# A change to a kernel

A Trainium2 kernel in raw Bass. Each change is traced through the code before it is run; then its result is given, and at the end why.

## The inputs

From the reference program:

~~~python
D_MODEL = 1024
BATCH = 1
SEQ = 512
DEPTH = 1
GLA_HEADS = 4
GLA_KEY_DIM = D_MODEL // 2
GLA_VALUE_DIM = D_MODEL
GLA_HEAD_K = GLA_KEY_DIM // GLA_HEADS
GLA_HEAD_V = GLA_VALUE_DIM // GLA_HEADS
GATE_RANK = 16
GATE_NORMALIZER = 16.0
CHUNK = 64
POOL_GROUPS = 4
POOL_WIDTH = D_MODEL // 2
POOL_GROUP_W = POOL_WIDTH // POOL_GROUPS
POOL_OUT_GROUP_W = D_MODEL // POOL_GROUPS
POOL_WINDOWS = (2, 4, 8, 16)
N_BRANCHES = 2
D_FF = -(-8 * D_MODEL // (3 * 256)) * 256
IN_WIDTH = 2 * GLA_KEY_DIM + 2 * GLA_VALUE_DIM + 2 * GATE_RANK + POOL_WIDTH + N_BRANCHES * D_MODEL
EPS = 1e-6
ATTN_HEADS = 8
ATTN_HEAD_DIM = 64
ATTN_WIDTH = ATTN_HEADS * ATTN_HEAD_DIM
DILATED_PATTERNS = ((128, 1), (512, 4), (2048, 16))
ATTN_BLOCK = 128
N_BUCKETS = 32
MAX_DISTANCE = 2048
NEG_INF = -1e30
HGRN_HEADS = 8
HGRN_KEY_DIM = 128
HGRN_VAL_DIM = 128
HGRN_FDIM = HGRN_HEADS * HGRN_KEY_DIM
HGRN_WIDTH = HGRN_HEADS * HGRN_VAL_DIM
HGRN_CHUNK = 64
_drawn_inputs = setup_inputs
def setup_inputs(seed=0):
    out = dict(first_inputs(seed))
    for name, value in second_inputs(seed + 1).items():
        if name != "x":
            out[name + "_2"] = value
    return out
def setup_inputs(seed=0):
    import zlib
    import numpy as np
    out = dict(_drawn_inputs(seed))
    spreads = {}
    factors = {'b_decay_fwd': 5.754,
     'b_decay_bwd': 5.541,
     'gla_norm': 3.584,
     'b_ada_2': 3.353,
     'norm_g_2': 2.896,
     'hgrn_onorm_g_2': 4.064,
     'hgrn_lb_2': 5.58}
    for name, (base, spread) in spreads.items():
        noise = np.random.default_rng([zlib.crc32(name.encode()), seed]).standard_normal(out[name].shape)
        drawn = base * np.exp(spread * noise) if base else spread * noise
        out[name] = __import__('jax').numpy.asarray(drawn.astype(out[name].dtype))
    for name, factor in factors.items():
        out[name] = (out[name] * factor).astype(out[name].dtype)
    return out
~~~

## The kernel

This version passes the check below. Parts that the changes do not touch are left out, as marked.

~~~python
import concourse.bass as bass
from concourse import mybir
from contextlib import ExitStack
import math
import numpy as np
P = 128
DM = 1024
L = 512
KT = DM // P
TT = L // P
GLA_HEADS, DK, DV, CHUNK = 4, 128, 256, 64
NCH = L // CHUNK
RANK = 16
LR = 2 * RANK
POOL_WINDOWS = (2, 4, 8, 16)
NG = len(POOL_WINDOWS)
PAD = 8
D_FF = 2816
FT = D_FF // P
A_HEADS, AE = 8, 64
Q_ORDER = (3, 0, 2, 1)
AW = A_HEADS * AE
H_HEADS = 8
N_BUCKETS, MAX_DISTANCE = 32, 2048
PATTERNS = ((128, 1), (512, 4), (2048, 16))
NEG_INF = -1e30
EPS = 1e-6
# ... lines 28 to 33 stand in the diff
C_GA = C_U + 512
C_GB = C_GA + DM
D_QA, D_KA, D_VA, D_ZA = 0, 512, 1024, 1536
D_QB, D_FB, D_IB, D_ZB = 2048, 3072, 4096, 5120
D_GA, D_GB = 6144, 7168
R_NM, R_GN, R_PS, R_NF, R_BF, R_BB, R_NG2, R_ADA = 0, 8, 16, 24, 32, 36, 40, 48
R_LB0, R_LB1, R_NFIN, R_C, R_ON, R_FG = 72, 80, 88, 96, 104, 105
U_LR, U_HEAD, U_C, U_POOL, U_BR, U_OUT = 0, 1, 17, 23, 24, 28
U_FIN, U_FOUT, U_ATT, U_HG, U_G2 = 32, 54, 70, 78, 94
U_BA, U_BB, U_OUT2, U_END = 102, 104, 108, 112
def first_tile(u):
    if u == 0:
        return 0
    if u <= U_POOL:
        return 2 * u - 1
    if u <= U_FOUT:
        return 53 + 2 * (u - U_BR)
    if u <= U_ATT:
        return 113 + (u - U_FOUT)
    if u <= U_BA:
        return 129 + 2 * (u - U_ATT)
    if u == U_BA + 1:
        return 197
    return 201 + 2 * (u - U_BB)
def shape_constants():
    f = np.float32
# ... lines 60 to 69 stand in the diff
        for c in range(PAD):
            for side, pos in ((0, c), (1, L - PAD + c)):
                lo, hi = max(pos - w // 2, 0), min(pos + w - w // 2, L)
                edge[g, side * PAD + c] = 1.0 / (hi - lo)
    dist = np.arange(BW) - (P - 1)
    n = np.maximum(dist, 0).astype(f)
    exact = N_BUCKETS // 2
    large = exact + (np.log(np.maximum(n, f(1)) / f(exact)) / f(np.log(MAX_DISTANCE / exact))
                     * f(N_BUCKETS - exact)).astype(np.int32)
    bucket = np.where(dist < exact, np.maximum(dist, 0), np.minimum(large, N_BUCKETS - 1))
    count = np.zeros(BW, np.int64)
    for window, dil in PATTERNS:
        count += (dist >= 0) & (dist <= window) & (dist % dil == 0)
    hot = np.zeros((N_BUCKETS + 1, BW), f)
    hot[bucket, np.arange(BW)] = count > 0
    hot[N_BUCKETS] = np.where(count > 0, np.log(np.maximum(count, 1)), NEG_INF)
    return {"ident": ident, "masks": masks, "edge": edge, "hot": hot}
def build(nc, inp, out):
    f32, f32r, u8 = mybir.dt.float32, mybir.dt.float32r, mybir.dt.uint8
# ... lines 89 to 91 left out
    BASE = (nc.sbuf_base + 31) // 32 * 32
    def at(name, kb, shape, dt=f32):
        return nc.alloc_sbuf_tensor_at(name, shape, dt, offset=BASE + int(kb * KB))
    raw = at("raw", 0, [P, 2, 16 * P])
    whi = at("whi", 16, [P, 2, 16 * P], f32r)
    wlo = at("wlo", 32, [P, 2, 16 * P], f32r)
    hhi = at("hhi", 48, [P, KT, L], f32r)
    hlo = at("hlo", 64, [P, KT, L], f32r)
    xres = at("xres", 80, [P, KT, L])
    sig_ga = at("sig_ga", 80, [P, KT, L])
    S0 = 96
    ident = at("ident", S0, [P, P])
    mean_dm = at("mean_dm", S0 + .5, [P, P])
# ... lines 105 to 111 stand in the diff
    eps_col = at("eps", S0 + 3.375, [P, 1])
    eps2_col = at("eps2", S0 + 3.46875, [P, 1])
    one_col = at("one_col", S0 + 3.40625, [P, 1])
    edge = at("edge", S0 + 3.5, [P, NG, 2 * PAD])
    amax = at("amax", S0 + 3.75, [P, 2, TT])
    xss, xrs = amax[:, 0, :], amax[:, 1, :]
    aden = at("aden", S0 + 4, [P, 2, TT])
    dec = at("dec", S0 + 4.25, [P, 2, NCH])
    gfac = at("gfac", S0 + 4.25, [P, 2, 2, NCH])
    relb = at("relb", S0 + 4.375, [P, A_HEADS])
    bdec = at("bdec", S0 + 4.40625, [P, 2, TT])
    tick = at("tick", S0 + 3.4375, [1, 8])
    A0 = 101.5
    mid_col = small[:, 0:8]
    silu_c = small[:, 8:16]
    g2_col = small[:, 16:24]
    xnat = at("xnat", A0 + 16, [P, TT, DM])
    grow = at("grow", A0 + 33, [KT, P])
# ... lines 130 to 136 stand in the diff
    nrs = at("nrs", A0 + 104.25, [P, L])
    nht = at("nht", A0 + 8, [P, 2, L])
    b_all = at("b_all", A0, [P, 8, L])
    o_all = at("o_all", A0 + 16, [P, KT, L])
    wlr = at("wlr", A0 + 58, [P, KT, LR])
    lrT = at("lrT", A0 + 44, [P, L])
    gq, gk = at("gq", A0 + 32, [P, L]), at("gk", A0 + 34, [P, L])
    lt = at("lt", A0 + 46, [P, 2, 2, L])
    gv = at("gv", A0 + 36, [P, TT, DV])
    gr = at("gr", A0 + 54, [P, 2, L])
    qe, ke = at("qe", A0 + 58, [P, 2, L]), at("ke", A0 + 62, [P, 2, L])
    kd = at("kd", A0 + 66, [P, 2, L])
    ex = at("ex", A0 + 70, [P, 3, L])
# ... lines 150 to 182 left out
    hq, hf = at("hq", A0 + 56, [P, L]), at("hf", A0 + 58, [P, L])
    hi_, hz = at("hi_", A0 + 60, [P, L]), at("hz", A0 + 62, [P, L])
    hk, hb = at("hk", A0 + 64, [P, L]), at("hb", A0 + 66, [P, L])
    hw = at("hw", A0 + 68, [P, LEVELS, L])
    hqe, hkd = at("hqe", A0 + 82, [P, L]), at("hkd", A0 + 84, [P, L])
    hkT = at("hkT", A0 + 86, [P, TT, P])
    hit = at("hit", A0 + 88, [P, TT, P])
    hsc = at("hsc", A0 + 90, [P, TT, P])
# ... lines 191 to 201 left out
    with ctx:
        acc = [ctx.enter_context(nc.psum_tensor(f"acc{b}", [P, L], f32)) for b in range(4)]
        M = [ctx.enter_context(nc.psum_tensor(f"mid{b}", [P, L], f32)) for b in range(4)]
        def sem(name):
            return ctx.enter_context(nc.semaphore(name))
        s_acc_free = [sem(f"acc_free{b}") for b in range(4)]
# ... lines 208 to 266 left out
        s_h_cp = sem("h_cp")
# ... lines 268 to 275 left out
        s_h_mask = sem("h_mask")
# ... lines 277 to 280 left out
        s_h_score = sem("h_score")
# ... lines 282 to 285 left out
        s_h_w = sem("h_w")
# ... lines 287 to 291 left out
        s_kv = sem("kv")
# ... lines 293 to 300 left out
        s_mask_src = sem("mask_src")
        s_masks = sem("masks")
# ... lines 303 to 402 left out
        def pe_part(bank, slot, j, k0, k1):
            for k in range(k0, k1):
                ws = slice(k * 2 * P + j * P, k * 2 * P + (j + 1) * P)
                nc.tensor.matmul(acc[bank][:, :], whi[:, slot, ws], hhi[:, k, :], start=(k == 0), stop=False)
                nc.tensor.matmul(acc[bank][:, :], whi[:, slot, ws], hlo[:, k, :], start=False, stop=False)
                last = nc.tensor.matmul(acc[bank][:, :], wlo[:, slot, ws], hhi[:, k, :], start=False,
                                        stop=(k == KT - 1))
            if k1 == KT:
                last.then_inc(s_acc_full, 1)
        def pe_values(bank, slot, pair, xh, xl):
            for t in (2 * pair, 2 * pair + 1):
                o = acc[bank][:, (t % 2) * DV:(t % 2 + 1) * DV]
                for k in range(KT):
                    h, lo = whi[:, slot, k * DV:(k + 1) * DV], wlo[:, slot, k * DV:(k + 1) * DV]
                    xs = slice(t * P, (t + 1) * P)
# ... lines 418 to 425 left out
        def TL(u0, c, per=0, i=0):
            t = first_tile(u0) + c
            if isinstance(i, int):
                t += per * i
                return t % 4, t + 1, t // 4
            return t % 4, t + 1 + i * per, t // 4 + i * (per // 4)
        def moved(u0, c, per=0, i=0):
            b, _, free = TL(u0, c, per, i)
            return s_acc_free[b], free + 1
# ... lines 435 to 450 left out
        def _(sp):
# ... lines 452 to 493 left out
            sp.wait_ge(*moved(U_OUT, KT - 1))
# ... lines 495 to 500 left out
            def ffn_out_load(i, j):
                u, half = U_FOUT + j + i * 4, FT // 2
                raw_free(sp, u)
                src = w_fout[(j % 2) * half * P:(j % 2 + 1) * half * P, :]
                sp.dma_start(rawk(j % 2, half, P), kview(src, i * 256 + (j // 2) * P, P))\
# ... lines 506 to 524 left out
            with sp.Fori(0, H_HEADS) as h:
                load_pair(U_HG + h * 2, 0, w_in2, D_QB + h * P, D_FB + h * P)
                load_pair(U_HG + 1 + h * 2, 1, w_in2, D_IB + h * P, D_ZB + h * P)
# ... lines 528 to 543 left out
        def _(act):
# ... lines 545 to 583 left out
            b, full, _ = TL(U_LR, 0)
            act.wait_ge(s_acc_full, full)
            A(lrT[:, :], acc[b][:, :], ACT.Copy).then_inc(s_acc_free[b], 1)
# ... lines 587 to 594 left out
            def head_evict_qk(h):
                for c, dst, sc in ((0, gq, DK ** -0.5), (1, gk, 1.0)):
                    b, full, _ = TL(U_HEAD, c, 8, h)
# ... lines 598 to 600 left out
                    A(dst[:, :], acc[b][:, :], ACT.Copy, scale=sc).then_inc(s_acc_free[b], 1)
# ... lines 602 to 619 left out
            def head_evict_ga(h):
                for c in range(2):
                    b, full, _ = TL(U_HEAD, 2 + c, 8, h)
                    act.wait_ge(s_acc_full, full)
                    A(cols(sig_ga, h * 2 + c), acc[b][:, :], ACT.Sigmoid).then_inc(s_acc_free[b], 1)
            def head_evict_v(h):
                for c in range(2):
                    b, full, _ = TL(U_HEAD, 4 + c, 8, h)
                    act.wait_ge(s_acc_full, full)
                    act.wait_ge(s_bias_out, 16)
                    A(gv[:, 2 * c:2 * c + 2, :].rearrange("p t v -> p (t v)"), acc[b][:, :], ACT.Copy)\
                        .then_inc(s_acc_free[b], 1)
            def head_evict_r(h):
                for c in range(2):
                    b, full, _ = TL(U_HEAD, 6 + c, 8, h)
# ... lines 635 to 690 left out
            for j in range(2):
                split_hi(act, U_C + j + 1, (j + 1) % 2)
                for c in range(2):
                    b, full, _ = TL(U_C, 2 * j + c)
                    act.wait_ge(s_acc_full, full)
                    act.wait_ge(s_upad_zero, 1)
                    A(upad[:, 2 * j + c, PAD:PAD + L], acc[b][:, :], ACT.Copy).then_inc(s_acc_free[b], 1)
                if j == 0:
                    gla_kdT(g)
            for j in range(4):
# ... lines 701 to 718 left out
                for c in range(2):
                    b, full, _ = TL(U_C, 4 + 2 * j + c)
                    act.wait_ge(s_acc_full, full)
                    act.wait_ge(s_der, 6 * GLA_HEADS)
                    A(gbm[:, 2 * j + c, :], acc[b][:, :], ACT.Sigmoid).then_inc(s_acc_free[b], 1)
# ... lines 724 to 730 left out
            for j in range(4):
# ... lines 732 to 735 left out
                for k in (2 * j, 2 * j + 1):
                    act.wait_ge(*moved(U_OUT, k))
# ... lines 738 to 743 left out
            def ffn_tile(i, j):
                act.wait_ge(s_f_norm, i * 2 + j + 1)
                A(fsg[:, j, :], fsg[:, j, :], ACT.Sigmoid).then_inc(s_f_sig, 1)
                bu, _, free = TL(U_FIN, 2 * j + 1, 4, i)
                act.wait_ge(s_acc_free[bu], free + 1)
# ... lines 749 to 792 left out
            def att_copy(i, c, dst, scale=1.0):
                b, full, _ = TL(U_ATT, c, 4, i)
                act.wait_ge(s_acc_full, full)
                A(dst[:, :], acc[b][:, :], ACT.Copy, scale=scale).then_inc(s_acc_free[b], 1)
            def att_evict0(i, first=False):
# ... lines 798 to 801 left out
            def att_evict1(i):
# ... lines 803 to 805 left out
                b, full, _ = TL(U_ATT, 3, 4, i)
# ... lines 807 to 847 left out
                att_iteration(i)
            def hg_split(h, j):
                v = U_HG + 1 + j
                split_hi(act, v + h * 2, v % 2, lin=first_tile(v - 1) + h * 4)
            def hg_evict_f(h):
                b, full, _ = TL(U_HG, 1, 4, h)
                act.wait_ge(s_acc_full, full)
                if later(h):
                    act.wait_ge(s_h_fg, h)
                A(hf[:, :], acc[b][:, :], ACT.Sigmoid).then_inc(s_acc_free[b], 1)
            def hg_evict_q(h):
                b, full, _ = TL(U_HG, 0, 4, h)
                act.wait_ge(s_acc_full, full)
# ... lines 861 to 867 stand in the diff
                act.wait_ge(s_acc_full, full)
                if not later(g):
                    act.wait_ge(s_av_tr, A_HEADS // 2)
                A(hi_[:, :], acc[b][:, :], ACT.Copy).then_inc(s_acc_free[b], 1)
            def hg_evict_z(g):
                b, full, _ = TL(U_HG, 3, 4, g)
                act.wait_ge(s_acc_full, full)
                if later(g):
                    act.wait_ge(s_h_out, g + 1)
                else:
                    act.wait_ge(s_a_out, A_HEADS // 2 + 1)
                A(hz[:, :], acc[b][:, :], ACT.Sigmoid).then_inc(s_hz_sig, 1)
            def hg_factors(g, last):
                nc.scalar.preload_act_table_set(LN_EXP)
                act.wait_ge(*moved(U_HG, 1, 4, g))
# ... lines 883 to 897 left out
                for lev in range(LEVELS):
                    act.wait_ge(s_h_df, g * 8 + 2 + lev)
                    A(hw[:, lev, :], hw[:, lev, :], ACT.Exp).then_inc(s_h_lex, 1)
# ... lines 901 to 904 left out
            def hg_copies(g):
                act.wait_ge(s_h_itr, g + 1)
                A(hit[:, :, :].rearrange("p t v -> p (t v)"), M[0][:, :], ACT.Copy).then_inc(s_h_cp, 1)
                act.wait_ge(s_h_ktr, g + 1)
                A(hkT[:, :, :].rearrange("p t k -> p (t k)"), M[1][:, :], ACT.Copy).then_inc(s_h_cp, 1)
# ... lines 910 to 924 left out
            def gate_evict(k):
                b, full, _ = TL(U_G2, k)
                act.wait_ge(s_acc_full, full)
                A((sga if k < KT else sgb)[:, k % KT, :], acc[b][:, :], ACT.Sigmoid).then_inc(s_acc_free[b], 1)
# ... lines 929 to 971 left out
            def out_tile(k):
                act.wait_ge(*moved(U_OUT2, k))
# ... lines 974 to 991 left out
        def _(dve):
            V = nc.vector
            def hold(a=0):
                V.memset(tick[:, a * 6:a * 6 + 1], 0.0)
# ... lines 996 to 1015 left out
            def norm_split(n, g, rs=nrs, shift=False):
# ... lines 1017 to 1024 left out
                for k in range(KT):
                    if k > 1:
                        dve.wait_ge(s_norm_lo, nth(n + 1) + k - 1)
                    V.scalar_tensor_tensor(nht[:, k % 2, :], xres[:, k, :], g(k), rs[:, :], ALU.mult, ALU.mult)\
# ... lines 1029 to 1070 left out
            def gla_derive(h):
                dve.wait_ge(*moved(U_HEAD, 0, 8, h))
                dve.wait_ge(*moved(U_HEAD, 1, 8, h))
                dve.wait_ge(s_b_ready, 8)
                for d in range(2):
                    b = cols(b_all, h + 4 * d).rearrange("p (n c) -> p n c", c=CHUNK)
                    e = CHUNK - 1 if d == 0 else 0
                    last = b[:, :, e:e + 1].to_broadcast([P, NCH, CHUNK])
# ... lines 1079 to 1088 left out
                for d in range(2):
                    dve.wait_ge(s_gdec, h * 4 + 2 * d + 2)
                    for out, src, c, done in ((qi, qe, 0, h * 6 + 3 * d + 1), (kf, kd, 1, h * 6 + 3 * d + 3)):
                        dve.wait_ge(s_der, done)
                        V.tensor_tensor(out[:, d, :].rearrange("p (n c) -> p n c", c=CHUNK),
                                        src[:, d, :].rearrange("p (n c) -> p n c", c=CHUNK),
                                        gfac[:, d, c, :].rearrange("p (n o) -> p n o", o=1)
                                        .to_broadcast([P, NCH, CHUNK]), ALU.mult).then_inc(s_gfac, 1)
                    V.tensor_tensor(bdec[:, d, :], gfac[:, d, 0, 1 - d::2], gfac[:, d, 1, d::2], ALU.mult)\
                        .then_inc(s_gfac, 1)
            def head_r(h):
                for c in range(2):
                    b, _, _ = TL(U_HEAD, 6 + c, 8, h)
                    dve.wait_ge(s_r_sig, h * 2 + c + 1)
                    V.tensor_tensor(gr[:, c, :], gr[:, c, :], acc[b][:, :], ALU.mult).then_inc(s_acc_free[b], 1)
            def gla_mask(g):
                V.memset(ga_sc[:, :, :], 0.0).then_inc(s_gmask, 1)
                for d in range(2):
                    dve.wait_ge(s_gsc, g * 2 + d + 1)
                    dve.wait_ge(s_gmask, g * 3 + d + 1)
                    dve.wait_ge(s_masks, 1)
                    hold()
                    m = masks[:, d:d + 1, :].to_broadcast([P, TT, P])
                    V.copy_predicated(ga_sc[:, :, :], m, M[2 + d][:, :].rearrange("p (t c) -> p t c", c=P))\
                        .then_inc(s_gmask, 1)
            def gla_states(g):
                for n in range(TT - 1):
                    for d in range(2):
                        kv = state_bank(d, n)
                        dve.wait_ge(s_kv, g * 3 + (d + 1 if n < 2 else 3))
                        if n == 0:
                            V.tensor_copy(st[:, d, 0, :], kv).then_inc(s_gst, 1)
                        else:
# ... lines 1122 to 1124 left out
                            V.scalar_tensor_tensor(st[:, d, n, :], st[:, d, n - 1, :], bdec[:, d, t:t + 1], kv,
# ... lines 1126 to 1129 left out
            def gla_final(g):
# ... lines 1131 to 1134 left out
                for j in range(2):
                    b, _, free = TL(U_HEAD, 6 + j, 8, g)
                    dve.wait_ge(s_gt, g * 2 + j + 1)
                    dve.wait_ge(s_acc_free[b], free + 1)
# ... lines 1139 to 1154 left out
            for m, w in enumerate(POOL_WINDOWS):
                dve.wait_ge(*moved(U_C, m))
# ... lines 1157 to 1197 left out
            for k in range(KT):
                b, full, free = TL(U_POOL, k)
                dve.wait_ge(s_acc_full, full)
                dve.wait_ge(*moved(U_C, 4 + k))
                V.scalar_tensor_tensor(gbm[:, k, :], acc[b][:, :], vcol[:, R_PS + k:R_PS + k + 1], gbm[:, k, :],
                                       ALU.mult, ALU.mult).then_inc(s_acc_free[b], 1)
            for k in range(KT):
                b, full, free = TL(U_BR, k)
                dve.wait_ge(s_acc_full, full)
                V.tensor_tensor(sig_ga[:, k, :], sig_ga[:, k, :], acc[b][:, :], ALU.mult)\
                    .then_inc(s_acc_free[b], 1)
                dve.wait_ge(s_acc_free[b], free + 1)
# ... lines 1210 to 1214 left out
            for k in range(KT):
                b, full, free = TL(U_OUT, k)
                dve.wait_ge(s_acc_full, full)
                dve.wait_ge(s_x_res, k + 1)
                V.tensor_tensor(xres[:, k, :], xres[:, k, :], acc[b][:, :], ALU.add).then_inc(s_acc_free[b], 1)
# ... lines 1220 to 1223 left out
            def ada_tile(n, slot):
                w = ada[:, slot, :, :]
                dve.wait_ge(s_ada_in[slot], (n - slot) * 8 + 16)
                V.tensor_tensor(w, w, silu_c.rearrange("p (k o) -> p k o", o=1).to_broadcast([P, KT, P]), ALU.mult)\
# ... lines 1228 to 1235 left out
            with dve.Fori(0, FT // 2) as i:
                for j in range(2):
                    ada_tile(i * 2 + j, j)
                    bg, gfull, gfree = TL(U_FIN, 2 * j, 4, i)
                    bu, full, ufree = TL(U_FIN, 2 * j + 1, 4, i)
# ... lines 1241 to 1244 left out
                    V.tensor_tensor(fsg[:, j, :], fsg[:, j, :], acc[bg][:, :], ALU.mult)\
                        .then_inc(s_acc_free[bg], 1)
                    dve.wait_ge(s_acc_full, full)
                    dve.wait_ge(s_acc_free[bg], gfree + 1)
                    V.tensor_tensor(faa[:, j, :], fsg[:, j, :], acc[bu][:, :], ALU.mult)\
                        .then_inc(s_acc_free[bu], 1)
# ... lines 1251 to 1258 left out
            def ffn_out(i, last=False):
                for j in range(4):
                    b, full, free = TL(U_FOUT, j, 4, i)
                    dve.wait_ge(s_acc_full, full)
                    y = ada[:, j % 2, 4:8, :].rearrange("p a n -> p (a n)")
                    V.tensor_tensor(y, acc[b][:, :], nrs[:, :], ALU.mult).then_inc(s_acc_free[b], 1)
                    dve.wait_ge(s_acc_free[b], free + 1)
# ... lines 1266 to 1307 left out
            def att_logits(g):
                dve.wait_ge(s_bias_in, g * 32 + 32)
                for m, q in enumerate(Q_ORDER):
                    n = (q + 1) * P
                    for a in range(2):
                        b, c0 = score_bank(q, a)
                        dve.wait_ge(s_score, g * 8 + 2 * max(m, 2 * (m == 1)) + a + 1)
                        hold(a)
# ... lines 1316 to 1329 left out
            def att_out(g):
                dve.wait_ge(s_apv, g + 2)
                b, _, free = TL(U_ATT, 3, 4, g)
                dve.wait_ge(s_acc_free[b], free + 1)
                V.tensor_tensor(cols(oa, g), az[:, :], M[2][:, :], ALU.mult).then_inc(s_a_out, 1)
            def att_z(i):
                b, _, _ = TL(U_ATT, 3, 4, i)
                dve.wait_ge(s_az_sig, i + 1)
                V.tensor_tensor(az[:, :], az[:, :], acc[b][:, :], ALU.mult).then_inc(s_acc_free[b], 1)
# ... lines 1339 to 1350 left out
            def hg_gate(dst, sigmoid, c, h):
                b, _, _ = TL(U_HG, c, 4, h)
                dve.wait_ge(sigmoid, h + 1)
                V.tensor_tensor(dst[:, :], dst[:, :], acc[b][:, :], ALU.mult).then_inc(s_acc_free[b], 1)
            def hg_factors(g):
                dve.wait_ge(*moved(U_HG, 0, 4, g))
                dve.wait_ge(*moved(U_HG, 1, 4, g))
                dve.wait_ge(s_lb, 9)
                V.tensor_scalar(hk[:, :], hf[:, :], col(lbt[:, 2, :], g), col(lbt[:, 1, :], g), ALU.mult, ALU.add)\
# ... lines 1360 to 1365 left out
                V.tensor_tensor(hkd[:, :].rearrange("p (n c) -> p n c", c=P),
                                b[:, :, P - 1:P].to_broadcast([P, TT, P]), b, ALU.subtract).then_inc(s_h_df, 1)
                for lev in range(LEVELS):
                    half = 1 << lev
                    nb = L // (2 * half)
                    bb = hb[:, :].rearrange("p (n c) -> p n c", c=2 * half)
                    ww = hw[:, lev, :].rearrange("p (n c) -> p n c", c=2 * half)
                    mid = bb[:, :, half - 1:half].to_broadcast([P, nb, half])
                    V.tensor_tensor(ww[:, :, 0:half], mid, bb[:, :, 0:half], ALU.subtract)
                    V.tensor_tensor(ww[:, :, half:], bb[:, :, half:], mid, ALU.subtract).then_inc(s_h_df, 1)
                dve.wait_ge(s_h_ex, g * 3 + 1)
                dve.wait_ge(s_h_fg, g + 1)
                V.tensor_tensor(hkd[:, :], hkd[:, :], hk[:, :], ALU.mult).then_inc(s_h_op, 1)
                dve.wait_ge(s_unit_lo, (g + 1) * 2 + (U_HG + 2))
                for lev in range(LEVELS):
                    half = 1 << lev
                    v3 = lambda t: t.rearrange("p (n c) -> p n c", c=2 * half)
                    ww = v3(hw[:, lev, :])
                    dve.wait_ge(s_h_lex, g * 7 + lev + 1)
                    V.tensor_tensor(ww[:, :, 0:half], ww[:, :, 0:half], v3(hk[:, :])[:, :, 0:half], ALU.mult)
                    V.tensor_tensor(ww[:, :, half:], ww[:, :, half:], v3(hq[:, :])[:, :, half:], ALU.mult)\
                        .then_inc(s_h_w, 1)
            def hg_query(g):
# ... lines 1389 to 1418 stand in the diff
                        dve.wait_ge(s_h_st, g * 3 + n)
                        V.scalar_tensor_tensor(hst[:, n, :], hst[:, n - 1, :], dec[:, 0, n:n + 1], kv, ALU.mult,
                                               ALU.add).then_inc(s_h_st, 1)
            def hg_final(g):
                dve.wait_ge(s_h_rs, g + 2)
                V.scalar_tensor_tensor(hsq[:, :], M[2][:, :], vcol[:, R_ON:R_ON + 1], hrs[:, :], ALU.mult, ALU.mult)\
                    .then_inc(s_h_t, 1)
                dve.wait_ge(s_h_t, g + 1)
                b, _, free = TL(U_HG, 3, 4, g)
# ... lines 1428 to 1433 stand in the diff
                    hg_final(g - 1)
                hg_query(g)
                hg_gate(hz, s_hz_sig, 3, g)
                hg_mask(g)
                hg_states(g)
                if not last:
                    hg_gate(hq, s_hq_sig, 0, g + 1)
            hg_iteration(0)
            with dve.Fori(1, H_HEADS - 1) as g:
                hg_iteration(g)
            hg_iteration(H_HEADS - 1, last=True)
            hg_final(H_HEADS - 1)
# ... lines 1446 to 1453 left out
            for k in range(KT):
                b, full, _ = TL(U_BA, k)
                dve.wait_ge(s_acc_full, full)
                dve.wait_ge(*moved(U_G2, k))
                V.tensor_tensor(sga[:, k, :], sga[:, k, :], acc[b][:, :], ALU.mult).then_inc(s_acc_free[b], 1)
            for k in range(KT):
                b, full, free = TL(U_BB, k)
                dve.wait_ge(s_acc_full, full)
                dve.wait_ge(*moved(U_G2, KT + k))
                V.tensor_tensor(sgb[:, k, :], sgb[:, k, :], acc[b][:, :], ALU.mult).then_inc(s_acc_free[b], 1)
                dve.wait_ge(s_acc_free[b], free + 1)
                dve.wait_ge(*moved(U_BA, k))
# ... lines 1466 to 1475 left out
            for k in range(KT):
                for m in {4: (0, 1), 5: (2,), 6: (3,), 7: (4, 5)}.get(k, ()):
                    y_evict(m)
                b, full, _ = TL(U_OUT2, k)
                dve.wait_ge(s_acc_full, full)
                V.scalar_tensor_tensor(xres[:, k, :], acc[b][:, :], mod[:, 2 * KT + k:2 * KT + k + 1], xres[:, k, :],
                                       ALU.mult, ALU.add).then_inc(s_acc_free[b], 1)
# ... lines 1483 to 1490 left out
        def _(pool):
# ... lines 1492 to 1501 left out
            pool.dma_start(mask_src[:, :, :], inp["masks"]).then_inc(s_mask_src, 16)
# ... lines 1503 to 1508 left out
            nc.gpsimd.tensor_copy(masks[:, :, :], mask_src[:, :, :]).then_inc(s_masks, 1)
# ... lines 1510 to 1515 left out
            for start, end, n in ((U_BR, U_FOUT, 16 * P), (U_FOUT, U_ATT, FT // 2 * P), (U_ATT + 2, U_END, 16 * P)):
# ... lines 1517 to 1519 left out
                with pool.Fori(0, (end - start) // 2) as i:
# ... lines 1521 to 1523 left out
        def _(pe):
            mm = nc.tensor.matmul
            def tile(u0, c, slot, j, per=0, i=0, nk=KT, ncol=2 * P, xh=hhi, xl=hlo):
                b, _, free = TL(u0, c, per, i)
                if later(free):
                    pe.wait_ge(s_acc_free[b], free)
                pe_tile(b, slot, j, nk, ncol, xh, xl)
            def unit_as_ready(u0, slot, ready, base, per=2, xh=hhi, xl=hlo, nk=KT):
                banks = []
                for j in range(per):
                    b, _, free = TL(u0, j)
                    pe.wait_ge(s_acc_free[b], free)
                    banks.append(b)
                for k in range(nk):
                    pe.wait_ge(ready, base + k + 1)
                    for j, b in enumerate(banks):
                        o, js = acc[b][:, :], slice((k * per + j) * P, (k * per + j + 1) * P)
                        mm(o, whi[:, slot, js], xh[:, k, :], start=(k == 0), stop=False)
                        mm(o, whi[:, slot, js], xl[:, k, :], start=False, stop=False)
                        last = mm(o, wlo[:, slot, js], xh[:, k, :], start=False, stop=(k == nk - 1))
                        if k == nk - 1:
                            last.then_inc(s_acc_full, 1)
            def units(u0, n, xh=hhi, xl=hlo, nk=KT, ncol=2 * P, ready=None, base=0):
                per = ncol // P
                for m in range(n):
                    pe.wait_ge(s_unit_lo, u0 + m + 1)
                    if m == 0 and ready is not None:
                        unit_as_ready(u0, u0 % 2, ready, base, per, xh, xl, nk)
# ... lines 1552 to 1554 left out
            def norm_mean(n):
# ... lines 1556 to 1558 left out
                if n == 1:
                    pe.wait_ge(s_mid_step, 1)
                    mm(M[1][:, :], mean_dm[:, :], faa[:, 1, :], start=True, stop=False)
                    mm(M[3][:, :], mean_dm[:, :], faa[:, 0, :], start=True, stop=False)
                    pe.wait_ge(s_mid_sq, KT + 1)
                    mm(M[1][:, :], mean_dm[:, :], fsg[:, 1, :], start=False, stop=False)
                    mm(M[1][:, :], mean_dm[:, :], fsg[:, 0, :], start=False, stop=True).then_inc(s_mid_sum, 1)
                    pe.wait_ge(s_norm_sq, nth(1) + KT)
                    mm(M[3][:, :], mean_dm[:, :], nsq[:, 0, :], start=False, stop=True).then_inc(s_norm_sum, 1)
                else:
                    mm(M[3][:, :], mean_dm[:, :], nacc[:, :], start=True, stop=True).then_inc(s_norm_sum, 1)
# ... lines 1570 to 1582 left out
            b, _, _ = TL(U_LR, 0)
            strips = P // LR
            for m in range(KT // strips):
                pe.wait_ge(s_norm_lo, (m + 1) * strips)
                for h in (hhi, hlo):
                    for c in range(strips):
                        k = m * strips + c
                        last = mm(acc[b][c * LR:(c + 1) * LR, :], wlr[:, k, :], h[:, k, :].bitcast(f32),
# ... lines 1591 to 1595 left out
            mm(M[3][0:A_HEADS, :], relb[0:N_BUCKETS + 1, :], hot[:, 0:L], start=True, stop=True)\
                .then_inc(s_bias_mm, 1)
            mm(M[2][0:A_HEADS, 0:BW - L], relb[0:N_BUCKETS + 1, :], hot[:, L:BW], start=True, stop=True)\
                .then_inc(s_bias_mm, 1)
            pe.wait_ge(*moved(U_LR, 0))
# ... lines 1601 to 1603 left out
            for i in range(8):
# ... lines 1605 to 1614 left out
                mm(M[i % 4][:, :], wup[:, i // 4, (i % 4) * P:(i % 4 + 1) * P], lrT[:, :], start=True, stop=True)\
                    .then_inc(s_up_mm, 1)
            def gla_scores(g):
                for d in range(2):
# ... lines 1619 to 1622 left out
                    for t in range(TT):
                        for c in range(2):
                            cs = slice(t * P + c * CHUNK, t * P + (c + 1) * CHUNK)
                            mm(M[2 + d][c * CHUNK:(c + 1) * CHUNK, cs], ke[:, d, cs], qe[:, d, cs], start=True,
                               stop=True, skip_group_check=True)
                for t in range(TT):
                    for d in range(2):
                        near = slice(t * P + d * CHUNK, t * P + (d + 1) * CHUNK)
                        far = slice(t * P + (1 - d) * CHUNK, t * P + (2 - d) * CHUNK)
                        last = mm(M[2 + d][d * CHUNK:(d + 1) * CHUNK, far], kd[:, d, near], qe[:, d, far], start=True,
# ... lines 1633 to 1640 left out
            def gla_kv(g):
                pe.wait_ge(s_kdT, g * 2 + 2)
                pe.wait_ge(*moved(U_HEAD, 4, 8, g))
                pe.wait_ge(*moved(U_HEAD, 5, 8, g))
                for d in range(2):
                    for n in range(2):
                        t = n if d == 0 else TT - 1 - n
                        last = mm(state_bank(d, n), kdT[:, d, t, :], gv[:, t, :], start=True, stop=True,
# ... lines 1649 to 1651 left out
                for d in range(2):
                    t = 2 - d
                    last = mm(state_bank(d, 2), kdT[:, d, t, :], gv[:, t, :], start=True, stop=True,
                              skip_group_check=True)
                last.then_inc(s_kv, 1)
            def gla_out(g):
                pe.wait_ge(s_gst, g * 6 + 6)
                for j in range(2):
                    js = slice(j * P, (j + 1) * P)
                    for t in range(TT):
                        mm(M[j][:, t * P:(t + 1) * P], gv[:, t, js], ga_sc[:, t, :], start=(t == 0), stop=False,
                           skip_group_check=True)
                    for t in range(1, TT):
                        mm(M[j][:, t * P:(t + 1) * P], st[:, 0, t - 1, js], qi[:, 0, t * P:(t + 1) * P], start=False,
                           stop=False, skip_group_check=True)
                    for t in range(TT - 1):
                        last = mm(M[j][:, t * P:(t + 1) * P], st[:, 1, TT - 2 - t, js], qi[:, 1, t * P:(t + 1) * P],
                                  start=False, stop=(t == TT - 2), skip_group_check=True)
                    last.then_inc(s_go, 1)
            def gla_sum(g):
                pe.wait_ge(s_gsq_sum, g + 1)
                mm(M[2][:, :], mean_dv[:, :], ex[:, 0, :], start=True, stop=True).then_inc(s_gsum, 1)
            def head_values(h, c):
                b, _, free = TL(U_HEAD, 4 + c, 8, h)
                if later(free):
                    pe.wait_ge(s_acc_free[b], free)
# ... lines 1678 to 1721 left out
            for gr_ in range(NG):
                pe.wait_ge(s_p_lo, gr_ + 1)
                for j in range(2):
                    b, _, free = TL(U_POOL, 2 * gr_ + j)
                    if later(free):
                        pe.wait_ge(s_acc_free[b], free)
                    ws = slice(gr_ * 2 * P + j * P, gr_ * 2 * P + (j + 1) * P)
                    mm(acc[b][:, :], pwhi[:, ws], phi[:, gr_, :], start=True, stop=False)
                    mm(acc[b][:, :], pwhi[:, ws], plo[:, gr_, :], start=False, stop=False)
                    mm(acc[b][:, :], pwlo[:, ws], phi[:, gr_, :], start=False, stop=True)\
# ... lines 1732 to 1745 left out
            def ada_tile(n, slot):
                pe.wait_ge(s_ada_sum, n + 1)
                mm(M[2][:, ds(n, 1)], ada[:, slot, 0, :], one_col[:, :], start=True, stop=True,
# ... lines 1749 to 1754 left out
            units(U_FIN, 1, ready=s_norm_lo, base=nth(1))
# ... lines 1756 to 1761 left out
            def ffn_out(i, j):
                half = FT // 2
                ks = slice(j % 2 * half, (j % 2 + 1) * half)
                pe.wait_ge(s_unit_lo, i * 4 + U_FOUT + j + 1)
                if j < 2:
                    pe.wait_ge(s_f_lo, (j + 1) * half)
                tile(U_FOUT, j, j % 2, 0, 4, i, nk=half, ncol=P, xh=ahi[:, ks, :], xl=alo[:, ks, :])
# ... lines 1769 to 1776 left out
            def tile_part(c, slot, j, i, k0, k1):
                b, _, free = TL(U_ATT, c, 4, i)
                if k0 == 0:
                    pe.wait_ge(s_acc_free[b], free)
                pe_part(b, slot, j, k0, k1)
            def att_scores(g, first, end):
                if first == 0:
                    pe.wait_ge(*moved(U_ATT, 0, 4, g))
                    pe.wait_ge(*moved(U_ATT, 1, 4, g))
                for m in range(first, end):
                    q = Q_ORDER[m]
                    for a in range(2):
                        b, c0 = score_bank(q, a)
                        r = slice(a * AE, (a + 1) * AE)
# ... lines 1791 to 1794 left out
                        mm(M[b][:, c0:c0 + (q + 1) * P], aq[r, q * P:(q + 1) * P], ak[r, 0:(q + 1) * P], start=True,
                           stop=True).then_inc(s_score, 1)
            def att_transposes(g, first, end):
                for m in range(first, end):
# ... lines 1799 to 1810 left out
            def att_values(g):
                pe.wait_ge(s_apt, g * 8 + 2)
                pe.wait_ge(*moved(U_ATT, 2, 4, g))
# ... lines 1814 to 1816 left out
            def att_pv(g):
                pe.wait_ge(s_apt, g * 8 + 8)
                pe.wait_ge(s_avt, g + 1)
                for j in range(TT):
                    for a in range(2):
                        r = slice(a * AE, (a + 1) * AE)
                        last = mm(M[2][r, j * P:L], avt[:, j, r], apt[a][:, j, j * P:L], start=(j == 0),
# ... lines 1824 to 1834 left out
                tile(U_ATT, 2, 1, 0, 4, i)
                att_transposes(g, 0, 3)
                tile_part(3, 1, 1, i, 0, KT // 2)
                att_transposes(g, 3, 4)
                att_values(g)
                tile_part(3, 1, 1, i, KT // 2, KT)
                att_pv(g)
            units(U_ATT, 1, ready=s_norm_lo, base=nth(2))
            pe.wait_ge(s_unit_lo, U_ATT + 2)
            tile(U_ATT, 2, 1, 0, 4)
            tile(U_ATT, 3, 1, 1, 4)
            with pe.Fori(1, A_HEADS // 2 + 1) as i:
                att_iteration(i)
# ... lines 1848 to 1860 stand in the diff
                pe.wait_ge(s_h_out, g + 1)
                pe.wait_ge(s_h_rs, g + 1)
                pe.wait_ge(*moved(U_HG, 2, 4, g))
                for t in range(TT):
                    last = nc.tensor.transpose(M[0][:, t * P:(t + 1) * P], hi_[:, t * P:(t + 1) * P], ident[:, :])
                last.then_inc(s_h_itr, 1)
                pe.wait_ge(s_h_op, g * 2 + 1)
# ... lines 1868 to 1906 stand in the diff
                    mm(M[2][:, t * P:(t + 1) * P], hit[:, t, :], hsc[:, t, :], start=(t == 0), stop=False,
                       skip_group_check=True)
                for t in range(1, TT):
                    last = mm(M[2][:, t * P:(t + 1) * P], hst[:, t - 1, :], hqe[:, t * P:(t + 1) * P], start=False,
                              stop=(t == TT - 1), skip_group_check=True)
                last.then_inc(s_h_o, 1)
            def hg_sum(g):
                pe.wait_ge(s_h_sq, g + 1)
                mm(M[3][:, :], mean_p[:, :], hsq[:, :], start=True, stop=True).then_inc(s_h_sum, 1)
            def hg_iteration(g, u0=None):
                if u0 is None:
                    u, base, h = (g + 1) * 2 + U_HG, U_HG, g + 1
                else:
                    u, base, h = u0, u0, 0
                pe.wait_ge(s_unit_lo, u + 1)
                tile(base, 0, 0, 0, 4, h)
                if later(g):
                    hg_sum(g - 1)
                tile(base, 1, 0, 1, 4, h)
# ... lines 1926 to 1938 stand in the diff
                hg_iteration(g)
            hg_iteration(H_HEADS - 1, U_G2)
            pe.wait_ge(s_unit_lo, U_G2 + 3)
            tile(U_G2, 4, 0, 0)
            hg_sum(H_HEADS - 1)
            tile(U_G2, 5, 0, 1)
            units(U_G2 + 3, 5)
            units(U_BA, 2, oahi, oalo, nk=AW // P, ncol=L, ready=s_oa_lo)
            units(U_BB, 4, ready=s_ob_lo)
            def y_transpose(k):
                pe.wait_ge(s_yT, k + 1)
                if k >= 3:
# ... lines 1951 to 1971 left out
            for t in range(TT):
                last = mm(M[3][:, t:t + 1], nacc[:, t * P:(t + 1) * P], mean_dm[:, 0:1], start=True, stop=True,
# ... lines 1974 to 1994 left out
~~~

## The check

Each version is built for the chip and then run in the instruction-level simulator with its race detector on. The run must end, and the outputs must be finite and agree with the reference within bounds. A version can fail by a data race, a semaphore race, a deadlock, NaN or inf, wrong values, a read of memory that it has not written, or a refusal by the build. The simulator fills memory that was never written with NaN and refuses most reads of bytes that still belong to an earlier tile.

## Change 1, to the kernel above

~~~diff
--- before.py
+++ after.py
@@ -28,6 +28,8 @@
 LEVELS = 7
 BW = 640
 STRIP = 32
+S_LEVELS = 5
+N_MASKS = 5
 C_Q, C_K, C_V, C_R = 0, 512, 1024, 2048
 C_LR = 3072
 C_U = C_LR + 2 * RANK
@@ -60,10 +62,15 @@
     ident = np.eye(P, dtype=f)
     s, t = np.arange(P)[:, None], np.arange(P)[None, :]
     masks = [s <= t, s > t]
-    for lev in range(LEVELS):
+    masks.append((s == t) | ((s // STRIP < t // STRIP)))
+    masks.append((s // STRIP == t // STRIP) & (s < t))
+    strip_levels = np.zeros((P, P), bool)
+    for lev in range(S_LEVELS):
         half = 1 << lev
-        masks.append((s // (2 * half) == t // (2 * half)) & (s % (2 * half) < half) & (t % (2 * half) >= half))
-    masks.append(s == t)
+        t16 = np.arange(STRIP).reshape(-1, 2, half)[:, 1, :].reshape(1, -1)
+        s32 = s % STRIP
+        strip_levels[:, lev * 16:(lev + 1) * 16] = (s32 // (2 * half) == t16 // (2 * half)) & (s32 % (2 * half) < half)
+    masks.append(strip_levels)
     masks = np.ascontiguousarray(np.stack(masks, 1).astype(f))
     edge = np.zeros((NG, 2 * PAD), f)
     for g, w in enumerate(POOL_WINDOWS):
@@ -105,7 +112,8 @@
     mean_dv = at("mean_dv", S0 + 4.5, [P, P])
     mean_p = at("mean_p", S0 + 5, [P, P])
     vcol = at("vcol", S0 + 1, [P, P])
-    masks = at("masks", S0 + 1.5, [P, LEVELS + 3, P], u8)
+    masks = at("masks", S0 + 1.5, [P, N_MASKS, P], u8)
+    hcs = at("hcs", S0 + 2.25, [P, P])
     mod = at("mod", S0 + 2.75, [P, 24])
     lbt = at("lbt", S0 + 3, [P, 6, 8])
     small = at("small", S0 + 3.25, [P, 32])
@@ -130,7 +138,7 @@
     vrow = at("vrow", A0 + 32, [P, P])
     hot = at("hot", A0 + 34, [N_BUCKETS + 1, BW])
     brow = at("brow", A0 + 37, [A_HEADS, BW])
-    mask_src = at("mask_src", A0 + 82, [P, LEVELS + 3, P])
+    mask_src = at("mask_src", A0 + 82, [P, N_MASKS, P])
     wup = at("wup", A0 + 40, [P, 2, L])
     nsq = at("nsq", A0, [P, 2, L])
     nacc = at("nacc", A0 + 4, [P, L])
@@ -861,7 +869,7 @@
                 if later(h):
                     act.wait_ge(s_h_op, h * 2)
                     act.wait_ge(s_h_w, h * 7)
-                    act.wait_ge(s_h_score, h * 8 - 7)
+                    act.wait_ge(s_h_score, h * 3 - 2)
                 A(hq[:, :], acc[b][:, :], ACT.Sigmoid).then_inc(s_hq_sig, 1)
             def hg_evict_i(g):
                 b, full, _ = TL(U_HG, 2, 4, g)
@@ -1389,30 +1397,35 @@
                 dve.wait_ge(s_h_ex, g * 3 + 3)
                 V.tensor_tensor(hqe[:, :], hqe[:, :], hq[:, :], ALU.mult).then_inc(s_h_op, 1)
             def hg_mask(g):
-                V.memset(hsc[:, :, :], 0.0).then_inc(s_h_mask, 1)
-                for n in range(LEVELS + 1):
-                    dve.wait_ge(s_h_score, g * 8 + n + 1)
-                    dve.wait_ge(s_h_mask, g * 9 + n + 1)
-                    dve.wait_ge(s_masks, 1)
+                for n in range(1, S_LEVELS + 1):
+                    half = 1 << (n - 1)
+                    if n == 1:
+                        dve.wait_ge(s_h_score, g * 3 + 2)
+                        dve.wait_ge(s_masks, 1)
+                    dve.wait_ge(s_h_mask, g * 7 + n + 1)
                     hold()
-                    scores = M[(n + 2) % 4][:, :]
-                    if n == 0:
-                        m = masks[:, 2 + LEVELS:3 + LEVELS, :].to_broadcast([P, TT, P])
-                        V.copy_predicated(hsc[:, :, :], m, scores.rearrange("p (t c) -> p t c", c=P))\
-                            .then_inc(s_h_mask, 1)
-                    else:
-                        half = 1 << (n - 1)
-                        nb = P // (2 * half)
-                        m = masks[:, n + 1, :].rearrange("p (o n c) -> p o n c", o=1, c=2 * half)[:, :, :, half:]
-                        V.copy_predicated(hsc[:, :, :].rearrange("p t (n c) -> p t n c", c=2 * half)[:, :, :, half:],
-                                          m.to_broadcast([P, TT, nb, half]),
-                                          scores.rearrange("p (t n c) -> p t n c", t=TT, c=2 * half)[:, :, :, half:])\
-                            .then_inc(s_h_mask, 1)
+                    m = masks[:, 4:5, (n - 1) * 16:n * 16].rearrange("p o (b c) -> p o b c", c=half)
+                    V.copy_predicated(hcs[:, :].rearrange("p (t b c) -> p t b c", t=TT, c=2 * half)[:, :, :, half:],
+                                      m.to_broadcast([P, TT, 16 // half, half]),
+                                      M[3][:, (n - 1) * 64:n * 64].rearrange("p (t b c) -> p t b c", t=TT, c=half))\
+                        .then_inc(s_h_mask, 1)
+                dve.wait_ge(s_h_mask, g * 7 + S_LEVELS + 2)
+                hold()
+                V.copy_predicated(hsc[:, :, :].rearrange("p t (b c) -> p t b c", c=STRIP),
+                                  masks[:, 3:4, :].rearrange("p o (b c) -> p o b c", c=STRIP)
+                                  .to_broadcast([P, TT, P // STRIP, STRIP]),
+                                  hcs[:, :].rearrange("p (t o c) -> p t o c", t=TT, o=1)
+                                  .to_broadcast([P, TT, P // STRIP, STRIP])).then_inc(s_h_mask, 1)
+                dve.wait_ge(s_h_score, g * 3 + 3)
+                dve.wait_ge(s_h_mask, g * 7 + S_LEVELS + 3)
+                hold()
+                V.copy_predicated(hsc[:, :, :], masks[:, 2:3, :].to_broadcast([P, TT, P]),
+                                  M[2][:, :].rearrange("p (t c) -> p t c", c=P)).then_inc(s_h_mask, 1)
             def hg_states(g):
                 dve.wait_ge(s_h_kv, g + 1)
                 dve.wait_ge(s_h_ex, g * 3 + 2)
                 for n in range(TT - 1):
-                    kv = M[3][:, n * P:(n + 1) * P]
+                    kv = M[0][:, n * P:(n + 1) * P]
                     if n == 0:
                         V.tensor_copy(hst[:, 0, :], kv).then_inc(s_h_st, 1)
                     else:
@@ -1428,6 +1441,8 @@
                 dve.wait_ge(s_acc_free[b], free + 1)
                 V.tensor_tensor(cols(ob, g), hsq[:, :], hz[:, :], ALU.mult).then_inc(s_h_out, 1)
             hg_gate(hq, s_hq_sig, 0, 0)
+            V.memset(hsc[:, :, :], 0.0).then_inc(s_h_mask, 1)
+            V.memset(hcs[:, :], 0.0).then_inc(s_h_mask, 1)
             def hg_iteration(g, last=False):
                 hg_factors(g)
                 if later(g):
@@ -1848,13 +1863,6 @@
             def right_halves(t, lev):
                 half = 1 << lev
                 return t.rearrange("p (n c) -> p n c", c=2 * half)[:, :, half:]
-            def score_strips(n):
-                half = 1 << max(n - 1, 0)
-                if 2 * half <= STRIP:
-                    blocks = [slice(c, c + STRIP) for c in range(0, P, STRIP)]
-                    return [(b, b, b) for b in blocks]
-                return [(slice(c, c + half), slice(c, c + half), slice(c + half, c + 2 * half))
-                        for c in range(0, P, 2 * half)]
             def hg_scores(g):
                 if isinstance(g, int) and g == 0:
                     pe.wait_ge(s_a_out, A_HEADS // 2 + 1)
@@ -1868,39 +1876,37 @@
                 for t in range(TT):
                     last = nc.tensor.transpose(M[1][:, t * P:(t + 1) * P], hkd[:, t * P:(t + 1) * P], ident[:, :])
                 last.then_inc(s_h_ktr, 1)
-            def hg_levels(g, first, end):
-                for n in range(first, end):
-                    if n == 0:
-                        pe.wait_ge(*moved(U_HG, 0, 4, g))
+                pe.wait_ge(*moved(U_HG, 0, 4, g))
+                for n in range(LEVELS + 1):
                     pe.wait_ge(s_h_w, g * 7 + max(n, 1))
-                    if n == 2:
-                        pe.wait_ge(s_h_cp, g * 2 + 1)
-                    if n == 3:
-                        pe.wait_ge(s_h_cp, g * 2 + 2)
-                    if n >= 4:
-                        pe.wait_ge(s_h_mask, g * 9 + n - 2)
+                    half = 1 << max(n - 1, 0)
                     for t in range(TT):
-                        for rows, left, right in score_strips(n):
-                            ls = slice(t * P + left.start, t * P + left.stop)
-                            rs = slice(t * P + right.start, t * P + right.stop)
-                            if n == 0:
-                                last = mm(M[2][rows, rs], hk[:, ls], hq[:, rs], start=True, stop=True,
+                        if n == 0:
+                            for c in range(0, P, STRIP):
+                                cs = slice(t * P + c, t * P + c + STRIP)
+                                last = mm(M[2][c:c + STRIP, cs], hk[:, cs], hq[:, cs], start=True, stop=True,
                                           skip_group_check=True)
-                            elif right == left:
-                                last = mm(right_halves(M[(n + 2) % 4][rows, rs], n - 1), hw[:, n - 1, ls],
-                                          right_halves(hw[:, n - 1, rs], n - 1), start=True, stop=True,
+                        elif n <= S_LEVELS:
+                            out = M[3][:, (n - 1) * 64 + t * 16:(n - 1) * 64 + (t + 1) * 16]
+                            for c in range(0, P, STRIP):
+                                cs = slice(t * P + c, t * P + c + STRIP)
+                                last = mm(out[c:c + STRIP, :].rearrange("p (b c) -> p b c", c=half), hw[:, n - 1, cs],
+                                          right_halves(hw[:, n - 1, cs], n - 1), start=True, stop=True,
                                           skip_group_check=True)
-                            else:
-                                last = mm(M[(n + 2) % 4][rows, rs], hw[:, n - 1, ls], hw[:, n - 1, rs], start=True,
+                        else:
+                            for c in range(0, P, 2 * half):
+                                ls = slice(t * P + c, t * P + c + half)
+                                rs = slice(t * P + c + half, t * P + c + 2 * half)
+                                last = mm(M[2][c:c + half, rs], hw[:, n - 1, ls], hw[:, n - 1, rs], start=True,
                                           stop=True, skip_group_check=True)
-                    last.then_inc(s_h_score, 1)
-            def hg_kv(g):
-                pe.wait_ge(s_h_mask, g * 9 + 7)
+                    if n in (0, S_LEVELS, LEVELS):
+                        last.then_inc(s_h_score, 1)
+                pe.wait_ge(s_h_cp, g * 2 + 2)
                 for n in range(TT - 1):
-                    last = mm(M[3][:, n * P:(n + 1) * P], hkT[:, n, :], hit[:, n, :], start=True, stop=True)
+                    last = mm(M[0][:, n * P:(n + 1) * P], hkT[:, n, :], hit[:, n, :], start=True, stop=True)
                 last.then_inc(s_h_kv, 1)
             def hg_out(g):
-                pe.wait_ge(s_h_mask, g * 9 + 9)
+                pe.wait_ge(s_h_mask, g * 7 + 9)
                 pe.wait_ge(s_h_st, g * 3 + 3)
                 pe.wait_ge(s_h_op, g * 2 + 2)
                 for t in range(TT):
@@ -1926,13 +1932,7 @@
                 pe.wait_ge(s_unit_lo, u + 2)
                 tile(base, 2, 1, 0, 4, h)
                 hg_scores(g)
-                hg_levels(g, 0, 4)
-                b, _, free = TL(base, 3, 4, h)
-                pe.wait_ge(s_acc_free[b], free)
-                pe_part(b, 1, 1, 0, KT // 2)
-                hg_levels(g, 4, LEVELS + 1)
-                hg_kv(g)
-                pe_part(b, 1, 1, KT // 2, KT)
+                tile(base, 3, 1, 1, 4, h)
                 hg_out(g)
             hg_iteration(0)
             with pe.Fori(1, H_HEADS - 1) as g:
~~~

### Trace

1. The hunks in order.
 - Constants: S_LEVELS = 5 and N_MASKS = 5.
 - Mask table: planes 0 and 1 kept; plane 2 is diagonal or earlier strip; plane 3 is same strip with s<t; plane 4 packs five 16-column level masks.
 - SBUF: `masks` shrinks to 5 planes, `hcs` is new at S0+2.25, `mask_src` shrinks.
 - ACT: the `s_h_score` wait becomes `h * 3 - 2`.
 - DVE: `hg_mask` is rewritten over M[3], hcs, hsc and M[2]; `hg_states` reads M[0]; two memsets now run once, before the loop.
 - PE: `score_strips` and `hg_levels` go; scores and kv move into `hg_scores`; kv goes to M[0]; tile 3 becomes one whole `tile` call; `hg_out` waits `g * 7 + 9`.

2. Space. u8 masks take 5*128 = 640 bytes, S0+1.5 to S0+2.125. hcs takes 512 bytes, S0+2.25 to S0+2.75, where `mod` starts. vcol ends at S0+1.5. The old masks ended at 2.75, so hcs stands wholly inside the retired part. No overlap.

3. Do the masks cover each pair s<=t once? Plane 2 takes the diagonal and strip pairs (0,1),(0,2),(0,3),(1,2),(1,3),(2,3). In M[2], n=0 writes the four 32x32 diagonal blocks. At n=6, half=32, rows 0:32 go to cols 32:64 and rows 64:96 to cols 96:128. At n=7, half=64, rows 0:64 go to cols 64:128. That is exactly the six strip pairs plus the diagonal. Undecayed off-diagonal values of n=0 fall under plane 2 false. `gla_mask` still uses planes 0 and 1. Covered.

4. Packed levels. For n=1, half=1: out is columns t*16..t*16+16, viewed as 16x1, and the rhs is 16 odd columns of the strip. For n=3, half=4: columns 128+t*16, 4 blocks of 4. For n=5, half=16: columns 256+t*16, one block of 16; the columns end at 320, below 512. The four strips share columns but sit in rows 0, 32, 64 and 96, different quadrants. The Trainium skill's PSUM page says a starting matmul clears written bits, not data, over bank and quadrant; every one of these matmuls starts and finishes its own result, so earlier columns keep their data.
 Plane 4 for lev uses `t16`, the same right-half order, and holds 80 of 128 columns. The DVE views are [128,4,16/half,half] on destination, mask and data alike. Shapes agree.

5. Expansion. `hcs[p, t*32+c]` holds row p against column c of p's own strip. Broadcasting over 4 strips under plane 3 keeps only the own strip with s<t. Each such position is refreshed every head by its one level, so no stale value passes. The left halves are zero from the memset. The operands are three free dimensions with zero steps, both SBUF inputs starting at partition 0; the rewrite has nothing there that a Vector operand cannot carry.

6. `s_h_mask` by hand. Two memsets give 2. At g=0, n=1 waits 2 and yields 3; n=3 waits 4 and yields 5; n=5 waits 6 and yields 7. The expansion waits 0+5+2 = 7 and yields 8; the last copy waits 8 and yields 9. `hg_out` waits 9. At g=1, n=1 waits 9, already there, and the end is 16 = 7+9. At g=7 the end is 58 = 49+9. Exact, with DVE the sole incrementer in the printed code.

7. `s_h_score`: n in (0,5,7) gives 3 per head. DVE waits g*3+2 for M[3] and g*3+3 for M[2]. ACT, before overwriting hq for head h, needs n=0 of head h-1: (h-1)*3+1 = 3h-2, as written. hk and hw are rewritten by `hg_factors(g+1)` only after DVE has met g*3+3. These agree.

8. Does kv in M[0] race? The old M[0] content is the transposed hi_, read by ACT; PE waits `s_h_cp` g*2+2 before kv, which covers both copies. DVE reads M[0] after `s_h_kv`. The next transposes into M[0] come after PE met `s_h_st` g*3+3 in `hg_out(g)`. Closed by that wait.

9. M[2] and M[3]. While DVE reads M[3], PE writes M[2] for n=6,7, M[0] and an acc bank. `hg_out` overwrites M[2] only after 7g+9, the final mask read. `hg_sum(g)` writes M[3] in PE order after that same wait. Scores of g+1 write M[3] and M[2] after the `s_h_rs` and `s_h_out` waits at the head of `hg_scores`. No two engines meet in a bank.

10. hsc is no longer cleared per head. Does DVE overwrite it while PE reads it in `hg_out(g)`? `hg_final(g)` comes before `hg_mask(g+1)` on DVE and waits `s_h_rs` g+2, downstream of `hg_sum(g)`, which PE issues after `hg_out(g)`; the Trainium skill says matmuls complete in program order. Zeros outside planes 2 and 3 persist if nothing else lives at A0+90..92 during these heads; lines 191 to 201 are left out, and no printed buffer falls there.

11. The early hsc memset: could attention still own those bytes? `hg_scores(0)` needs `s_a_out` at 5, and after the first `hg_gate` call the printed DVE code has no `att_out`, so the last `att_out(3)` precedes the memset on DVE. It waits `s_apv` at 5, after PE's last attention reads. The attention layout itself is left out, but its PE readers have ended by then.

12. Deadlock from merging tile 3? The old second part came after all levels, kv and a mask wait, so its `s_acc_full` already depended on more. The new PE sequence needs `s_h_w`, `s_h_cp` and `moved(U_HG, 0, 4, g)`, all of which the old one needed before finishing that tile. `tile` itself waits `s_acc_free[b]`; its bank is freed by `hg_gate(hz, ..., g)`, before `hg_mask` on DVE and independent of `hg_out(g)`. In the last trip base is U_G2 with h=0, as tiles 0 to 2 use. It makes progress.

13. Forecast: no fault follows from the printed lines. The riskiest access is the move of kv to M[0], closed by `pe.wait_ge(s_h_cp, g * 2 + 2)` before and `pe.wait_ge(s_h_st, g * 3 + 3)` after; the residue is the unprinted tenants of hsc's bytes. The version is expected to pass.

Verdict before the run: it passes the check (chance of passing: 88 in 100).

### Result

The version passed the check. It also gave the right result on a Trainium2 chip.

## Why change 1 passed

A near version failed with a data race:

~~~text
PsumBankConflict: PSUM bank conflict (core 0): DVE READ(mid3) and the earlier PE WRITE(mid3) both use PSUM bank 7, partitions 0-31, and nothing orders them: the earlier instruction is PE instruction #4383 and engine DVE is only synchronized with PE instructions through #4350.
Prior Instruction I-6127 :  PE Matmult wait:S[h_w]>=4 out=[dt.float32@mid3_set+192:[[512, 32], [1, 16]]] in=[dt.float32@hw_144_set+1544:[[3584, 128], [16, 2], [1, 8]], dt.float32@hw_144_set+1536:[[3584, 128], [1, 32]]] start_tensor_calc=True stop_tensor_calc=True tile_size=(128, 32) tile_position=(0, 0) 
[cut]
~~~

From that version to this one:

~~~diff
--- before.py
+++ after.py
@@ -870,5 +870,5 @@
                     act.wait_ge(s_h_op, h * 2)
                     act.wait_ge(s_h_w, h * 7)
-                    act.wait_ge(s_h_score, h * 8 - 7)
+                    act.wait_ge(s_h_score, h * 3 - 2)
                 A(hq[:, :], acc[b][:, :], ACT.Sigmoid).then_inc(s_hq_sig, 1)
             def hg_evict_i(g):
@@ -1400,7 +1400,8 @@
                 for n in range(1, S_LEVELS + 1):
                     half = 1 << (n - 1)
-                    dve.wait_ge(s_h_score, g * 8 + n + 1)
+                    if n == 1:
+                        dve.wait_ge(s_h_score, g * 3 + 2)
+                        dve.wait_ge(s_masks, 1)
                     dve.wait_ge(s_h_mask, g * 7 + n + 1)
-                    dve.wait_ge(s_masks, 1)
                     hold()
                     m = masks[:, 4:5, (n - 1) * 16:n * 16].rearrange("p o (b c) -> p o b c", c=half)
@@ -1410,4 +1411,5 @@
                         .then_inc(s_h_mask, 1)
                 dve.wait_ge(s_h_mask, g * 7 + S_LEVELS + 2)
+                hold()
                 V.copy_predicated(hsc[:, :, :].rearrange("p t (b c) -> p t b c", c=STRIP),
                                   masks[:, 3:4, :].rearrange("p o (b c) -> p o b c", c=STRIP)
@@ -1415,5 +1417,5 @@
                                   hcs[:, :].rearrange("p (t o c) -> p t o c", t=TT, o=1)
                                   .to_broadcast([P, TT, P // STRIP, STRIP])).then_inc(s_h_mask, 1)
-                dve.wait_ge(s_h_score, g * 8 + LEVELS + 1)
+                dve.wait_ge(s_h_score, g * 3 + 3)
                 dve.wait_ge(s_h_mask, g * 7 + S_LEVELS + 3)
                 hold()
@@ -1898,5 +1900,6 @@
                                 last = mm(M[2][c:c + half, rs], hw[:, n - 1, ls], hw[:, n - 1, rs], start=True,
                                           stop=True, skip_group_check=True)
-                    last.then_inc(s_h_score, 1)
+                    if n in (0, S_LEVELS, LEVELS):
+                        last.then_inc(s_h_score, 1)
                 pe.wait_ge(s_h_cp, g * 2 + 2)
                 for n in range(TT - 1):
~~~

The easiest place to break was bank `mid3`. All five packed levels now write disjoint columns of M[3], so DVE reading level n while PE still writes level n+1 touches one bank from two engines. The printed line that prevents it is `dve.wait_ge(s_h_score, g * 3 + 2)` at n == 1, paired with `if n in (0, S_LEVELS, LEVELS)` on PE: the second increment of each head comes with the last n=5 matmul, so DVE starts only when PE has left M[3] for M[2].

The near version incremented after every level and waited `g * 8 + n + 1` per level. Its message shows that overlap: DVE read mid3 while a PE Matmult with `wait:S[h_w]>=4`, an operand of 2 blocks of 8 columns at a step of 16 and output at `mid3_set+192` was unordered with it. Column 192 is (4-1)*64, so the writer is level n=4 of head 0; DVE was likely reading an earlier level.

The rule is in the message and in the Trainium skill's PSUM page: two engines must not use one bank and quadrant together, disjoint columns included. Later, `pe.wait_ge(s_h_mask, g * 7 + 9)` in `hg_out` keeps PE's next M[3] write, `hg_sum`, behind the copies. M[2] is guarded likewise by `g * 3 + 3`.

The trace in hindsight. The forecast was right. Steps 7 and 9 decided it: the score count of 3 per head and PE's having left M[3] before DVE reads it. Step 9 names the bank but does not quote the n == 1 wait, which stands in step 7. Step 13 ranks M[0] as riskiest; the near run points at M[3] instead, a matter of ranking.

Recounted: 2 memsets + 5 + 2 = 9 at g=0, 16 at g=1, 58 at g=7; columns end at 4*64+64 = 320; 3(h-1)+1 = 3h-2. These hold. No step's conclusion is false, but one sentence of step 5 is: "The left halves are zero from the memset." A column that is a left half at one level is a right half at another, except column 0 of a strip; what stays zero in hcs is each place with s >= t, and plane 3 leaves those out.

Steps 10 and 11 rested on left-out lines about the tenants of hsc's bytes; the pass settles that doubt for the simulator, and the separate chip result was right.

To carry over. When several matmul results are packed into one PSUM bank and PE does not wait for the reader between them, check that the reading engine waits for the last matmul into that bank and quadrant, since a wait per column slice leaves the bank shared.
